# A change to a kernel

A Trainium2 kernel in raw Bass. Each change is traced through the code before it is run; then its result is given, and at the end why.

## The inputs

From the reference program:

~~~python
D_MODEL = 1024
BATCH = 1
SEQ = 1024
DEPTH = 1
DEC_BATCH = 8
DEC_SEQ = 1
PAST_LEN = 4096
PAGE_SIZE = 128
N_META = 16
SSD_HEADS = 8
SSD_HEAD_DIM = 64
SSD_WIDTH = SSD_HEADS * SSD_HEAD_DIM
SSD_GROUPS = 2
D_STATE = 64
CONV_W = 4
CONV_DIM = SSD_WIDTH + 2 * SSD_GROUPS * D_STATE
SSD_CHUNK = 128
MLA_HEADS = 8
QK_NOPE = 64
QK_ROPE = 32
QK_DIM = QK_NOPE + QK_ROPE
V_DIM = 64
MLA_WIDTH = MLA_HEADS * V_DIM
Q_LORA = 384
KV_LORA = 256
ROPE_THETA = 10000.0
Q_BLOCK = 128
ATTN_SCALE = QK_DIM ** -0.5
D_FF = -(-8 * D_MODEL // (3 * 256)) * 256
EPS = 1e-6
IN_COLS = SSD_WIDTH + CONV_DIM + SSD_HEADS + Q_LORA + KV_LORA + QK_ROPE
IN_SPLITS = (SSD_WIDTH, SSD_WIDTH + CONV_DIM, SSD_WIDTH + CONV_DIM + SSD_HEADS,
             SSD_WIDTH + CONV_DIM + SSD_HEADS + Q_LORA, IN_COLS - QK_ROPE)
kernel_name = 'hybrid_ssd_mla_meta_decoder_step'
~~~

The reference program's inputs, by name, type and shape:

~~~text
x_prompt: float32 [1, 1024, 1024]
x_sample: float32 [8, 1, 1024]
cache_kv_latent: float32 [1, 320, 128, 256]
cache_k_rope: float32 [1, 320, 128, 32]
state_conv: float32 [1, 8, 3, 768]
state_ssm: float32 [1, 8, 8, 64, 64]
page_table: int32 [8, 32]
meta_tokens: float32 [16, 1024]
attn_norm_g: float32 [1, 1024]
w_in: float32 [1, 1024, 1960]
conv_w: float32 [1, 4, 768]
conv_b: float32 [1, 768]
dt_bias: float32 [1, 8]
a_log: float32 [1, 8]
d_skip: float32 [1, 8]
ssd_norm_g: float32 [1, 512]
q_norm_g: float32 [1, 384]
w_uq: float32 [1, 384, 768]
kv_norm_g: float32 [1, 256]
w_ukv: float32 [1, 256, 1024]
q_head_g_nope: float32 [1, 64]
q_head_g_rope: float32 [1, 16]
k_head_g_nope: float32 [1, 64]
k_head_g_rope: float32 [1, 16]
mla_out_g: float32 [1, 512]
w_out: float32 [1, 1024, 1024]
ffn_norm_g: float32 [1, 1024]
w_gate: float32 [1, 1024, 2816]
w_up: float32 [1, 1024, 2816]
w_down: float32 [1, 2816, 1024]
~~~

## The kernel

This version passes the check below. Parts that the changes do not touch are left out, as marked.

~~~python
import math
from contextlib import ExitStack
import concourse.bass as bass
from concourse import mybir
F32 = mybir.dt.float32
F32R = mybir.dt.float32r
I32 = mybir.dt.int32
ALU = mybir.AluOpType
ACT = mybir.ActivationFunctionType
AXX = mybir.AxisListType.X
RMAX = bass.bass_isa.ReduceOp.max
ds = bass.ds
# ... lines 13 to 70 left out
def tiles_block(nc, a, s, regions, loads):
# ... lines 72 to 79 left out
    ps = ctx.enter_context(nc.psum_tensor("t_ps", [P, 8, 512], F32))
# ... lines 81 to 138 left out
    LAST = NT
# ... lines 140 to 156 left out
    yd_ready yo_ready yo_taken yd_taken y_done y_squared y_rstd y_normed st_ready state_done stout_ready stout_copied""".split()
    S = {n: sem(n) for n in names}
# ... lines 159 to 162 left out
    def after(eng, name, n):
        if n > 0:
            eng.wait_ge(S[name], n)
# ... lines 166 to 183 left out
    def _(sp):
# ... lines 185 to 299 left out
        for t in range(1, NT + 1):
# ... lines 301 to 305 left out
            data("y_normed", t)
# ... lines 307 to 317 left out
        data("y_normed", LAST + 1)
# ... lines 319 to 327 left out
    def _(pool):
# ... lines 329 to 371 left out
            pool_steps(pool, pool.tensor_tensor(out=stq[0:R, H:2 * H], in0=stq[0:R, H:2 * H],
                                                in1=stq[0:R, 4 * H:4 * H + 1].to_broadcast([R, H]), op=ALU.add))
            out(rstd(stq[0:R, 3 * H:4 * H], stq[0:R, H:2 * H]), "k_rstd")
            pool.wait_ge(S["q_sums"], t + 1)
            out(rstd(stq[0:R, 2 * H:3 * H], stq[0:R, 0:H]), "q_rstd")
        def mask_c(t):
            R = rows(t)
            pool.wait_ge(S["conv_silu"], t + 1)
            after(pool, "yo_ready", t)
            out(pool.tensor_tensor(out=cz[:, :, 0:R], in0=bc(conv[:, CT - 1, 0:R], SG, 1), in1=gmask[:, :, 0:R],
                                   op=ALU.mult), "cz_ready")
        def decayed(t):
            C = chunk(t)
            pool.wait_ge(S["seg_exp"], t + 1)
            pool.wait_ge(S["cb_taken"], t + 1)
            for g in range(SG):
                own = seg[t % 2][0:C, 4 * g:4 * g + 4, 0:C]
                ins = pool.tensor_tensor(out=own, in0=own, in1=bc(cbm[0:C, g, 0:C], 4, 1), op=ALU.mult)
            out(ins, "att_ready")
        def weighted(t):
            C = chunk(t)
            pool.wait_ge(S["xdt_ready"], t + 1)
            if t == 0:
                pool.wait_ge(S["dec_done"], 1)
            out(pool.tensor_tensor(out=by_head(xw[0:C, :], SP_), in0=by_head(xdt[0:C, :], SP_),
                                   in1=bc(dts[0:C, DEC, t, :], SP_, 2), op=ALU.mult), "xw_ready")
            pool.wait_ge(S["xs_copied"], t + 1)
            after(pool, "y_done", t)
            out(pool.tensor_tensor(out=by_head(dx[0:C, :], SP_), in0=by_head(xs[0:C, :], SP_),
                                   in1=bc(d_skip[0:C, :], SP_, 2), op=ALU.mult), "dx_ready")
        def y_norm(t):
            C = chunk(t)
            pool.wait_ge(S["y_squared"], t + 1)
            out(rstd(sty[0:C, 2:4], sty[0:C, 0:2]), "y_rstd")
        pool_steps(pool, pool.memset(ident[:, :], 0.0))
        pool_steps(pool, pool.affine_select(out=ident[:, :], in_=ident[:, :], compare_op=ALU.not_equal, fill=1.0,
                                            base=0, pattern=[[-1, P]], channel_multiplier=1))
        pool.memset(mhalf[:, :], -0.5)
        pool_steps(pool, pool.memset(eps[:, :], EPS))
        norm_x(0)
        pool.memset(ones[:, :], 1.0)
        pool_steps(pool, pool.memset(upper[:, :], 1.0))
        pool.affine_select(out=upper[:, :], in_=upper[:, :], compare_op=ALU.is_ge, fill=0.0, base=0,
                           pattern=[[1, P]], channel_multiplier=-1)
        pool.memset(dts[:, DTZ, :, :], 0.0)
        pool_steps(pool, pool.memset(dts[:, V, :, :], 0.0))
        out(pool.memset(junk_kr[:, :], 0.0), "consts")
        norm_x(1)
        latent_rstd(0)
        rope_key(0)
        for t in range(NT + 1):
            if t + 2 <= LAST:
                norm_x(t + 2)
            if t < LAST:
                latent_rstd(t + 1)
                rope_key(t + 1)
            if t == LAST:
                pool.wait_ge(S["kv_ready"], LAST + 1)
                out(pool.memset(raw[0][:, :, 0:3], 0.0), "halo_clear")
            rope_queries(t)
            head_rstd(t)
        pool.wait_ge(S["kvu_ready"], LAST + 1)
        pool.memset(state[:, :], 0.0)
        pool_steps(pool, pool.memset(gmask[:, :, :], 0.0))
        pool_steps(pool, pool.memset(gmask[0:SN, 0, :], 1.0))
        out(pool.memset(gmask[SN:P, 1, :], 1.0), "masks")
# ... lines 438 to 446 stand in the diff
        y_norm(LAST)
    @block.scalar
    def _(act):
        act.preload_act_table_set("natural_log_exp_and_others")
        act.dma_start(attn_g[:, :], a["attn_norm_g"].rearrange("o (k p) -> p (o k)", p=P)).then_inc(gain_loaded, 16)
        def copy(dst, src, name):
            out(act.activation(dst, src, ACT.Copy), name)
        def square_x(t):
            R = rows(t)
            act.wait_ge(x_loaded[t % 2], 16 * (t // 2 + 1))
            if t == 0:
                act.wait_ge(sample_loaded, 16)
            after(act, "x_normed", t)
            after(act, "q_sums", t - 2)
            out(act.activation(junk[0:R, :], x[t % 2][0:R, :], ACT.Square, scale=D ** -0.5,
                               accum_out=stx[0:R, 0:1]), "x_squared")
        def high_rows(t):
            R = rows(t)
            if t >= 3:
                act.wait_ge(xT_stored, 32 * (t - 2))
            for j in range(2):
                act.wait_ge(S[f"xT_ready{j}"], t + 1)
                copy(high_x(t)[:, 4 * j:4 * j + 4, 0:R], turned(j, 4, R), f"xh_done{j}")
        def high_w1(kd):
            act.wait_ge(weights[kd], 16)
            out(act.activation(w1_hi[:, kd, :], w1_raw[:, kd, :], ACT.Copy, scale=attn_g[:, kd:kd + 1]), "w1_hi")
        def high_w2(kd):
            act.wait_ge(weights[kd], 32)
            if kd == BEFORE:
                act.wait_ge(S["kv_ready"], LAST + 1)
            out(act.activation(w2_hi(kd), w2_raw[:, kd, :], ACT.Copy, scale=attn_g[:, kd:kd + 1]), "w2_hi")
        def square_queries(t):
            R = rows(t)
            act.wait_ge(S["dq_ready"], t + 1)
            after(act, "cl_normed", t)
            out(act.activation(junk_cl[0:R, 0:QL], ps[0:R, 2, SH:N_DQ], ACT.Square, scale=QL ** -0.5, accum_out=stc[0:R, 0:1]),
                "dq_squared")
        def square_latents(t):
            R = rows(t)
            act.wait_ge(S["kv_ready"], t + 1)
            out(act.activation(junk_cl[0:R, QL:QL + KL], ps[0:R, 3, 0:KL], ACT.Square, scale=KL ** -0.5, accum_out=stc[0:R, 1:2]),
                "kv_squared")
            after(act, "kr_done", t)
            copy(krc[0:R, :], ps[0:R, 3, KL:N_KV], "kr_taken")
        def high_latents(t):
            R = rows(t)
            for j, n in ((0, 4), (1, 1)):
                act.wait_ge(S[f"clT_ready{j}"], t + 1)
                copy(clh[:, 4 * j:4 * j + n, 0:R], turned(j, n, R), f"clh_done{j}")
        def copy_keys(t):
            R = rows(t)
            free(act, "kT", t)
            for j, b in ((0, 4), (1, 5)):
                act.wait_ge(S[f"kT_ready{j}"], t + 1)
                copy(kT[:, 4 * j:4 * j + 4, 0:R], ps[0:QK, b, 0:4 * R].rearrange("p (h r) -> p h r", r=R), f"kT_copied{j}")
        def copy_queries(t):
            R = rows(t)
            act.wait_ge(S["q_ready"], t + 1)
            if t == 1:
                act.wait_ge(odd_qk, 32)
            copy(q[0:R, :, :].rearrange("p (b h) d -> p b (h d)", b=2), ps[0:R, 4:6, 0:4 * QK], "q_copied")
        def copy_values(t):
            R = rows(t)
            act.wait_ge(S["kvu_ready"], t + 1)
            act.wait_ge(S["x_squared"], min(t + 3, LAST + 1))
            up = ps[0:R, 6:8, :].rearrange("p b (h d) -> p b h d", d=NOPE + VD)
# ... lines 513 to 570 left out
        def square_y(t):
            C = chunk(t)
            act.wait_ge(S["y_done"], t + 1)
            w = SW // SG
            for g in range(SG):
                ins = act.activation(junk_y[0:C, g * w:(g + 1) * w], y[0:C, g * w:(g + 1) * w], ACT.Square,
                                     scale=w ** -0.5, accum_out=sty[0:C, g:g + 1])
            out(ins, "y_squared")
# ... lines 579 to 587 left out
            flat = lambda i, d=dts: d[:, i, :, :].rearrange("p t h -> p (t h)")
            act.wait_ge(S["acs_ready"], 1)
            act.activation(flat(ACS), ps[:, 3, 0:n], ACT.Copy)
            act.activation(flat(EACS), ps[:, 3, 0:n], ACT.Exp)
            out(act.activation(flat(DLAST), ps[:, 3, n:2 * n], ACT.Exp), "acs_taken")
        def decays():
            n = (NT + 1) * SH
            flat = lambda i, d: d[:, i, :, :].rearrange("p t h -> p (t h)")
            act.wait_ge(S["acsT_ready"], 1)
            copy(acsT[:, :], ps[0:n, 1, 3 * P:4 * P], "acsT_copied")
            act.wait_ge(S["din_done"], 1)
            out(act.activation(flat(DEC, dts), flat(DIN, dtt), ACT.Exp), "dec_done")
        square_x(0)
        square_x(1)
        high_rows(0)
        act.wait_ge(gain_loaded, 16)
        for kd in range(KD):
            high_w1(kd)
            if kd == 0:
                high_rows(1)
        square_queries(0)
        square_latents(0)
        act.wait_ge(up_loaded, 32)
        act.wait_ge(smalls, 16 * 10)
        for n in range(KQ):
            out(act.activation(uq_hi[:, n, :], uq_raw[:, n, :], ACT.Copy, scale=qn_g[:, n:n + 1]), "uq_hi")
        high_latents(0)
        for n in range(KV):
            copy(ukv_hi[:, n, :], ukv_raw[:, n, :], "ukv_hi")
        for t in range(NT + 1):
            if t > 0:
                high_latents(t)
            if t + 2 <= LAST:
                square_x(t + 2)
            if 1 <= t < 1 + BEFORE:
                high_w2(t - 1)
            if t < LAST:
                square_queries(t + 1)
                square_latents(t + 1)
            else:
                cumulative()
                copy_z(0)
            if t > 0:
                copy_keys(t - 1)
            if t + 2 <= LAST:
                high_rows(t + 2)
            if t == LAST - 1:
                for kd in range(BEFORE, KD):
                    high_w2(kd)
            copy_queries(t)
            if t == LAST - 1:
                steps_from()
            if t == LAST:
                decays()
            copy_values(t)
            if t == LAST - 1:
                act.wait_ge(S["dt_w"], 1)
                out(act.activation(dtt[:, LN, :, :], dtt[:, W, :, :], ACT.Ln), "dt_ln")
            square_heads(t)
        act.wait_ge(S["sconv_ready"], 1)
        turned_taps = ps[:, 3, P:P + CT * N_TAPS].rearrange("p (c r) -> p c r", c=CT)
        act.activation(sT[:, :, 0:CW0], turned_taps[:, :, 0:CW0], ACT.Copy)
        out(act.activation(sT[:, :, CW0:N_TAPS], turned_taps[:, :, CW0:N_TAPS], ACT.Copy, scale=0.5), "sconv_copied")
        copy_xbc(0)
        keep_raw(0)
        copy_keys(LAST)
# ... lines 654 to 666 stand in the diff
                tanh_conv(t + 1)
                copy_z(t + 1)
                exp_seg(t + 1)
        square_y(LAST)
        act.preload_act_table_set("natural_log_exp_and_others")
        act.wait_ge(S["stout_ready"], 1)
        copy(stout[:, :, :], ps[:, 5, 0:2 * P].rearrange("p (b n) -> p b n", b=2), "stout_copied")
    @block.vector
    def _(dve):
        def norm_x(t):
            R = rows(t)
            dve.wait_ge(S["x_rstd"], t + 1)
            out(dve.tensor_scalar(x[t % 2][0:R, :], x[t % 2][0:R, :], stx[0:R, 2:3], None, ALU.mult), "x_normed")
        def low_rows(t):
            R = rows(t)
            for j in range(2):
                dve.wait_ge(S[f"xh_done{j}"], t + 1)
                out(dve.tensor_tensor(out=low_x(t)[:, 4 * j:4 * j + 4, 0:R], in0=turned(j, 4, R),
                                      in1=high_x(t)[:, 4 * j:4 * j + 4, 0:R].bitcast(F32), op=ALU.subtract), f"xl_done{j}")
        def low_w1(kd):
            dve.wait_ge(S["w1_hi"], kd + 1)
            out(dve.scalar_tensor_tensor(out=w1_lo[:, kd, :], in0=w1_raw[:, kd, :], scalar=attn_g[:, kd:kd + 1],
                                         in1=w1_hi[:, kd, :].bitcast(F32), op0=ALU.mult, op1=ALU.subtract), "w1_lo")
        def low_w2(kd):
            dve.wait_ge(S["w2_hi"], kd + 1)
            out(dve.scalar_tensor_tensor(out=w2_lo[:, kd, :], in0=w2_raw[:, kd, :], scalar=attn_g[:, kd:kd + 1],
                                         in1=w2_hi(kd).bitcast(F32), op0=ALU.mult, op1=ALU.subtract), "w2_lo")
        def take_steps(t):
            R = rows(t)
            dve.wait_ge(S["dq_squared"], t + 1)
            out(dve.tensor_tensor(out=dts[0:R, V, t, :], in0=ps[0:R, 2, 0:SH], in1=dt_b[0:R, :], op=ALU.add), "dt_taken")
        def norm_latents(t):
            R = rows(t)
            dve.wait_ge(S["cl_rstd"], t + 1)
            dve.tensor_scalar(cq[0:R, :], ps[0:R, 2, SH:N_DQ], stc[0:R, 2:3], None, ALU.mult)
            free(dve, "lat", t)
            dve.wait_ge(S["kr_taken"], t + 1)
            out(dve.scalar_tensor_tensor(out=lat[0:R, :], in0=ps[0:R, 3, 0:KL], scalar=stc[0:R, 3:4], in1=kvn_g[0:R, :],
                                         op0=ALU.mult, op1=ALU.mult), "cl_normed")
        def low_latents(t):
            R = rows(t)
            for j, n in ((0, 4), (1, 1)):
                dve.wait_ge(S[f"clh_done{j}"], t + 1)
                out(dve.tensor_tensor(out=cll[:, 4 * j:4 * j + n, 0:R], in0=turned(j, n, R),
                                      in1=clh[:, 4 * j:4 * j + n, 0:R].bitcast(F32), op=ALU.subtract), f"cll_done{j}")
        def keep_queries(t):
            R = rows(t)
            free(dve, "qT", t)
            for j, b in ((0, 6), (1, 7)):
                dve.wait_ge(S[f"qT_ready{j}"], t + 1)
                out(dve.tensor_scalar(qT[:, 4 * j:4 * j + 4, 0:R], ps[0:QK, b, 0:4 * R].rearrange("p (h r) -> p h r", r=R),
                                      gqk[:, 0:1], None, ALU.mult), f"qT_copied{j}")
        def head_sums(t):
            R = rows(t)
            dve.wait_ge(S["kn_squared"], t + 1)
            out(dve.tensor_reduce(stq[0:R, H:2 * H], ksq[0:R, :, :], AXX, ALU.add), "k_sums")
            dve.wait_ge(S["q_squared"], t + 1)
            out(dve.tensor_reduce(stq[0:R, 0:H], qsq[0:R, :, :], AXX, ALU.add), "q_sums")
        def norm_heads(t):
            R = rows(t)
            dve.wait_ge(S["k_rstd"], t + 1)
            dve.wait_ge(S["v_copied"], t + 1)
            if t == 1:
                dve.wait_ge(odd_qk, 32)
            out(dve.tensor_tensor(out=k[0:R, :, 0:NOPE].rearrange("p (b h) d -> p b h d", b=2),
                                  in0=ps[0:R, 6:8, :].rearrange("p b (h d) -> p b h d", d=NOPE + VD)[:, :, :, 0:NOPE],
# ... lines 733 to 741 left out
                dve.wait_ge(S[f"qT_copied{j}"], LAST + 1)
            dve.wait_ge(S["halo_clear"], 1)
            dve.wait_ge(S["sconv_copied"], 1)
            dve.wait_ge(S["raw_copied1"], 1)
            states = sT[:, :, 0:CW0].rearrange("p c (b k) -> p c b k", k=3)
            for kk in range(4):
                tap = bc(conv_w[:, :, kk], META, 2), bc(conv_w[:, :, kk], NS, 2)
                srcs = raw[0][:, :, kk:kk + META], raw[0][:, :, 3 + META:3 + ODD] if kk == 3 else states[:, :, :, kk]
                for lo, hi, w, src in zip((0, META), (META, ODD), tap, srcs):
                    dst = summed[:, :, lo:hi] if kk == 0 else ex[:, :, lo:hi]
                    ins = dve.tensor_tensor(out=dst, in0=src, in1=w, op=ALU.mult)
                dve_steps(dve, ins)
                more = bc(conv_b, ODD, 2) if kk == 0 else ex[:, :, 0:ODD]
                ins = dve.tensor_tensor(out=summed[:, :, 0:ODD], in0=summed[:, :, 0:ODD], in1=more, op=ALU.add)
                if kk < 3:
                    dve_steps(dve, ins)
            out(ins, "conv_done")
            out(dve.tensor_copy(raw[0][:, :, P:P + 3], raw[0][:, :, META:META + 3]), "halo_done")
        def convolve(t):
            dve.wait_ge(S["tap_done"], t)
            for kk in range(1, 4):
                for j in range(CT):
                    ins = dve.scalar_tensor_tensor(out=summed[:, j, :], in0=raw[t % 2][:, j, kk:kk + P],
                                                   scalar=conv_w[:, j, kk:kk + 1], in1=summed[:, j, :],
                                                   op0=ALU.mult, op1=ALU.add)
                if kk < 3:
                    dve_steps(dve, ins)
            out(ins, "conv_done")
        def gate(dst, tanh, src):
            return dve.scalar_tensor_tensor(out=dst, in0=tanh, scalar=1.0, in1=src, op0=ALU.add, op1=ALU.mult)
        def silu_conv(t):
            R = rows(t)
            dve.wait_ge(S["conv_tanh"], t + 1)
            out(gate(conv[:, :, 0:R], ex[:, :, 0:R], summed[:, :, 0:R]), "conv_silu")
        def silu_z(t):
            R = rows(t)
            dve.wait_ge(S["z_tanh"], t + 1)
            out(gate(z[t % 2][0:R, :], zex[0:R, :], z[t % 2][0:R, :]), "z_silu")
        def steps_from():
            dve.wait_ge(S["dt_exp"], 1)
            dve_steps(dve, dve.tensor_scalar(dtt[:, W, :, :], dtt[:, U, :, :], 1.0, None, ALU.add))
            out(dve.scalar_tensor_tensor(out=dtt[:, W1, :, :], in0=dtt[:, W, :, :], scalar=-1.0, in1=dtt[:, U, :, :],
                                         op0=ALU.add, op1=ALU.subtract), "dt_w")
        def steps_done():
            dve.wait_ge(S["dt_ln"], 1)
            dve.wait_ge(S["dt_w"], 1)
            dve.tensor_tensor(out=dtt[:, LN, :, :], in0=dtt[:, LN, :, :], in1=dtt[:, W1, :, :], op=ALU.subtract)
            dve_steps(dve, dve.tensor_scalar(dts[:, V, :, :], dts[:, V, :, :], 0.0, None, ALU.max))
            dve_steps(dve, dve.tensor_tensor(out=dts[:, DT, :, :], in0=dts[:, V, :, :], in1=dtt[:, LN, :, :], op=ALU.add))
            dve.wait_ge(S["a_exp"], 1)
            for dst, src, R in ((dta_s[:, :], dts[0:ODD, DT, 0, :], ODD), (dts[0:META, DTZ, 0, :], dts[0:META, DT, 0, :], META)):
                dve.scalar_tensor_tensor(out=dst, in0=src, scalar=-1.0, in1=neg_a[0:R, :], op0=ALU.mult, op1=ALU.mult)
            out(dve.scalar_tensor_tensor(out=dts[:, DTZ, 1:, :], in0=dts[:, DT, 1:, :], scalar=-1.0, in1=bc(neg_a[:, :], NT, 1),
                                         op0=ALU.mult, op1=ALU.mult), "dt_done")
        def decays():
            n = (NT + 1) * SH
            flat = lambda i, d=dts: d[:, i, :, :].rearrange("p t h -> p (t h)")
            dve.wait_ge(S["acs_taken"], 1)
            out(dve.tensor_tensor(out=flat(DIN, dtt), in0=ps[:, 3, n:2 * n], in1=flat(ACS), op=ALU.subtract), "din_done")
        def segments(t):
            C = chunk(t)
            dve.wait_ge(acs_spread[t % 2], 16 * (t // 2 + 1))
            for h in range(SH):
                own = seg[t % 2][0:C, h, 0:C]
                ins = dve.tensor_scalar(own, own, dts[0:C, ACS, t, h:h + 1], 0.0, ALU.subtract, ALU.min)
            out(ins, "seg_done")
        def outputs(t):
            C = chunk(t)
            dve.wait_ge(S["yo_ready"], t + 1)
            out(dve.tensor_tensor(out=by_head(y[0:C, :], SP_), in0=by_head(ps[0:C, 5, :], SP_),
                                  in1=bc(dts[0:C, EACS, t, :], SP_, 2), op=ALU.mult), "yo_taken")
            dve.wait_ge(S["yo_taken"], t + 1)
            out(dve.tensor_tensor(out=y[0:C, :], in0=y[0:C, :], in1=ps[0:C, 4, :], op=ALU.add), "yd_taken")
            dve.wait_ge(S["yd_taken"], t + 1)
            dve.wait_ge(S["dx_ready"], t + 1)
            dve_steps(dve, dve.tensor_tensor(out=y[0:C, :], in0=y[0:C, :], in1=dx[0:C, :], op=ALU.add))
            dve.wait_ge(S["z_silu"], t + 1)
            out(dve.tensor_tensor(out=y[0:C, :], in0=y[0:C, :], in1=z[t % 2][0:C, :], op=ALU.mult), "y_done")
        def norm_y(t):
            C = chunk(t)
            dve.wait_ge(S["y_rstd"], t + 1)
            if t > 1:
                dve.wait_ge(stored[("ys", "ys1")[t % 2]], t // 2 * 16)
            w = SW // SG
            for g in range(SG):
                ins = dve.tensor_scalar(ys[t % 2][0:C, g * w:(g + 1) * w], y[0:C, g * w:(g + 1) * w], sty[0:C, 2 + g:3 + g],
                                        None, ALU.mult)
            out(ins, "y_normed")
        def carry(t):
            half = [slice(0, SN), slice(SN, P)]
            dve.wait_ge(S["yo_ready"], t + 1)
            for g in range(SG):
                ins = dve.tensor_tensor(out=by_head(state[half[g], :], SP_), in0=by_head(state[half[g], :], SP_),
                                        in1=bc(dts[half[g], DLAST, t, 4 * g:4 * g + 4], SP_, 2), op=ALU.mult)
            dve_steps(dve, ins)
            dve.wait_ge(S["st_ready"], t + 1)
            for g in range(SG):
                ins = dve.tensor_tensor(out=state[half[g], :], in0=state[half[g], :],
                                        in1=ps[half[g], 4, 256 * g:256 * (g + 1)], op=ALU.add)
            out(ins, "state_done")
        def scaled(t):
            C = chunk(t)
            dve.wait_ge(S["xs_copied"], t + 1)
            after(dve, "xw_ready", t)
            out(dve.tensor_tensor(out=by_head(xdt[0:C, :], SP_), in0=by_head(xs[0:C, :], SP_),
                                  in1=bc(dts[0:C, DT, t, :], SP_, 2), op=ALU.mult), "xdt_ready")
        def masked(t):
            C = chunk(t)
            dve.wait_ge(S["cb_ready"], t + 1)
            out(dve.tensor_tensor(out=cbm[0:C, :, 0:C], in0=ps[0:C, 5, 2 * P:2 * P + 2 * C].rearrange("p (g i) -> p g i", g=SG),
                                  in1=bc(upper[0:C, 0:C], SG, 1), op=ALU.mult), "cb_taken")
        norm_x(0)
        norm_x(1)
        low_rows(0)
        dve.wait_ge(gain_loaded, 16)
        for kd in range(KD):
            low_w1(kd)
            if kd == 0:
                low_rows(1)
        dve.wait_ge(smalls, 16 * 10)
        dve.wait_ge(S["consts"], 1)
        out(dve.tensor_tensor(out=gqk[:, :], in0=gqk[:, :], in1=gk[:, :], op=ALU.mult), "gains")
        dve.wait_ge(S["gains"], 1)
        take_steps(0)
        norm_latents(0)
        for n in range(KQ):
            dve.wait_ge(S["uq_hi"], n + 1)
            out(dve.scalar_tensor_tensor(out=uq_lo[:, n, :], in0=uq_raw[:, n, :], scalar=qn_g[:, n:n + 1],
                                         in1=uq_hi[:, n, :].bitcast(F32), op0=ALU.mult, op1=ALU.subtract), "uq_lo")
        low_latents(0)
        for n in range(KV):
            dve.wait_ge(S["ukv_hi"], n + 1)
            out(dve.tensor_tensor(out=ukv_lo[:, n, :], in0=ukv_raw[:, n, :], in1=ukv_hi[:, n, :].bitcast(F32), op=ALU.subtract),
                "ukv_lo")
        for t in range(NT + 1):
            if t > 0:
                low_latents(t)
            if t + 2 <= LAST:
                norm_x(t + 2)
            if 1 <= t < 1 + BEFORE:
                low_w2(t - 1)
            if t < LAST:
                take_steps(t + 1)
                norm_latents(t + 1)
            else:
                steps_done()
                decays()
            if t > 0:
                keep_queries(t - 1)
            if t + 2 <= LAST:
                low_rows(t + 2)
            if t == LAST - 1:
                for kd in range(BEFORE, KD):
                    low_w2(kd)
                steps_from()
            head_sums(t)
            norm_heads(t)
        silu_z(0)
        keep_queries(LAST)
        convolve_first()
        silu_conv(0)
        segments(0)
# ... lines 904 to 914 stand in the diff
                silu_conv(t + 1)
        outputs(LAST)
        carry(LAST)
        norm_y(LAST)
    @block.tensor
    def _(pe):
        def product(dst, lhsT, rhs, name):
            for n, (l, r) in enumerate(zip(lhsT, rhs)):
                ins = pe.matmul(dst, l, r, start=(n == 0), stop=(n == len(lhsT) - 1))
            if name:
                out(ins, name)
        def split_product(dst, hi, lo, w_hi, w_lo, name, before=None):
            for n in range(len(hi)):
                if before:
                    before(n)
                for l, r in ((hi[n], w_hi[n]), (hi[n], w_lo[n]), (lo[n], w_hi[n])):
                    ins = pe.matmul(dst, l, r, start=(n == 0 and l is hi[n] and r is w_hi[n]),
                                    stop=(n == len(hi) - 1 and l is lo[n]))
            if name:
                out(ins, name)
        def turn(dst, srcs, name):
            for d, src in zip(dst, srcs):
                ins = pe.transpose(d, src, ident[0:src.shape[0], 0:src.shape[0]])
            out(ins, name)
        def stationary(t):
            R = rows(t)
            return [high_x(t)[:, kd, 0:R] for kd in range(KD)], [low_x(t)[:, kd, 0:R] for kd in range(KD)]
        def turn_x(t):
            R = rows(t)
            pe.wait_ge(S["x_normed"], t + 1)
            for j in range(2):
                after(pe, f"xl_done{j}", t)
                after(pe, f"cll_done{j}", t - 1)
                turn([ps[:, j, n * R:(n + 1) * R] for n in range(4)],
                     [x[t % 2][0:R, kd * P:(kd + 1) * P] for kd in range(4 * j, 4 * j + 4)], f"xT_ready{j}")
        def project_queries(t):
            R = rows(t)
            for j in range(2):
                pe.wait_ge(S[f"xl_done{j}"], t + 1)
            after(pe, "cl_normed", t)
            after(pe, "dt_taken", t)
            split_product(ps[0:R, 2, 0:N_DQ], *stationary(t), [w1_hi[:, kd, 0:N_DQ] for kd in range(KD)],
                          [w1_lo[:, kd, 0:N_DQ] for kd in range(KD)], "dq_ready")
        def project_latents(t):
            R = rows(t)
            after(pe, "cl_normed", t)
            after(pe, "kr_taken", t)
            split_product(ps[0:R, 3, 0:N_KV], *stationary(t), [w1_hi[:, kd, N_DQ:N_A] for kd in range(KD)],
                          [w1_lo[:, kd, N_DQ:N_A] for kd in range(KD)], "kv_ready")
        def turn_latents(t):
            R = rows(t)
            pe.wait_ge(S["cl_normed"], t + 1)
            for j in range(2):
                after(pe, f"xl_done{j}", min(t + 2, LAST + 1))
            turn([ps[:, 0, n * R:(n + 1) * R] for n in range(4)],
                 [cq[0:R, n * P:(n + 1) * P] for n in range(3)] + [lat[0:R, 0:P]], "clT_ready0")
            turn([ps[:, 1, 0:R]], [lat[0:R, P:2 * P]], "clT_ready1")
        def up_queries(t):
            R = rows(t)
            for j in range(2):
                pe.wait_ge(S[f"cll_done{j}"], t + 1)
                after(pe, f"kT_copied{j}", t)
            if t == 0:
                pe.wait_ge(S["uq_lo"], KQ)
            w = 4 * QK
            for b in range(2):
# ... lines 981 to 992 left out
                              [ukv_lo[:, n, b * 512:(b + 1) * 512] for n in range(KV)], "kvu_ready" if b else None)
        def turn_heads(t):
            R = rows(t)
            pe.wait_ge(S["k_normed"], t + 1)
            pe.wait_ge(S["q_copied"], t + 1)
            for j, b in ((0, 4), (1, 5)):
                turn([ps[0:QK, b, n * R:(n + 1) * R] for n in range(4)],
                     [k[0:R, 4 * j + n, :] for n in range(4)], f"kT_ready{j}")
            pe.wait_ge(S["q_normed"], t + 1)
            for j, b in ((0, 6), (1, 7)):
                turn([ps[0:QK, b, n * R:(n + 1) * R] for n in range(4)],
                     [q[0:R, 4 * j + n, :] for n in range(4)], f"qT_ready{j}")
        def project_xbc(t):
            R = rows(t)
            if t == 0:
                for j in range(2):
                    pe.wait_ge(S[f"cll_done{j}"], LAST + 1)
                pe.wait_ge(S["w2_lo"], KD)
                pe.wait_ge(S["acsT_copied"], 1)
            else:
                pe.wait_ge(xT_loaded[t % 2], 32 * ((t + 1) // 2))
                pe.wait_ge(S["xbc_copied"], t)
                pe.wait_ge(S["raw_copied1"], t)
            for b, lo, hi in ((0, SW, SW + 512), (1, SW + 512, N_B)):
                split_product(ps[0:R, b, 0:hi - lo], *stationary(t), [w2_hi(kd)[:, lo:hi] for kd in range(KD)],
                              [w2_lo[:, kd, lo:hi] for kd in range(KD)], "xbc_ready" if b else None)
        def project_z(t):
            R = rows(t)
            if t == 0:
                pe.wait_ge(S["cl_normed"], LAST + 1)
                pe.wait_ge(S["dt_taken"], LAST + 1)
            else:
                pe.wait_ge(S["xs_copied"], t)
            split_product(ps[0:R, 2, :], *stationary(t), [w2_hi(kd)[:, 0:SW] for kd in range(KD)],
                          [w2_lo[:, kd, 0:SW] for kd in range(KD)], "z_ready",
                          (lambda kd: pe.wait_ge(S["w2_lo"], kd + 1)) if t == 0 else None)
        def turn_xbc(t):
            R = rows(t)
            pe.wait_ge(S["xbc_copied"], t + 1)
            after(pe, "raw_copied0", t)
            if t == 0:
                pe.wait_ge(S["sconv_copied"], 1)
            turn([ps[:, 3, n * R:(n + 1) * R] for n in range(4)], [xbcn[0:R, n * P:(n + 1) * P] for n in range(4)], "xbcT_ready0")
            turn([ps[:, 1, 256 + n * R:256 + (n + 1) * R] for n in range(2)],
                 [xbcn[0:R, n * P:(n + 1) * P] for n in range(4, CT)], "xbcT_ready1")
        def state_in(t):
            C = chunk(t)
            pe.wait_ge(S["xw_ready"], t + 1)
            pe.wait_ge(S["yd_taken"], t + 1)
            product(ps[:, 4, :], [bn[0:C, 0:P]], [xw[0:C, :]], "st_ready")
        def turn_conv(t):
            R = rows(t)
            pe.wait_ge(S["conv_silu"], t + 1)
            pe.wait_ge(S["z_tanh"], t + 1)
            turn([ps[0:R, 2, n * P:(n + 1) * P] for n in range(4)], [conv[:, n, 0:R] for n in range(4)], "xs_ready")
            after(pe, "yo_taken", t)
            nb = 2 if t == 0 else 1
            if t == 0:
                pe.wait_ge(S["din_done"], 1)
            turn([ps[0:R, 5, n * P:(n + 1) * P] for n in range(nb)], [conv[:, 4 + n, 0:R] for n in range(nb)], "bT_ready")
        def outer(t):
            C = chunk(t)
            pe.wait_ge(S["cz_ready"], t + 1)
            pe.wait_ge(S["bn_copied"], t + 1)
            product(ps[0:C, 5, 2 * P:2 * P + 2 * C], [conv[:, 4, 0:C]], [cz[:, :, 0:C]], "cb_ready")
        def scan_outputs(t):
# ... lines 1059 to 1069 stand in the diff
        turn_x(0)
        turn_x(1)
        for j in range(2):
            pe.wait_ge(S[f"xl_done{j}"], 1)
        hi, lo = stationary(0)
        for kd in range(KD):
            pe.wait_ge(S["w1_lo"], kd + 1)
            for bank, c0, c1, name in ((2, 0, N_DQ, "dq_ready"), (3, N_DQ, N_A, "kv_ready")):
                for l, r in ((hi, w1_hi), (hi, w1_lo), (lo, w1_hi)):
                    ins = pe.matmul(ps[0:ODD, bank, 0:c1 - c0], l[kd], r[:, kd, c0:c1],
                                    start=(kd == 0 and l is hi and r is w1_hi), stop=(kd == KD - 1 and l is lo))
                if kd == KD - 1:
                    out(ins, name)
        n = (NT + 1) * SH
        for t in range(NT + 1):
            turn_latents(t)
            if t < LAST:
                project_queries(t + 1)
                project_latents(t + 1)
            else:
                project_z(0)
                pe.wait_ge(S["dt_done"], 1)
                flat = dts[:, DTZ, :, :].rearrange("p t h -> p (t h)")
                product(ps[:, 3, 0:n], [upper[:, :]], [flat], None)
                product(ps[:, 3, n:2 * n], [ones[:, :]], [flat], "acs_ready")
            if t > 0:
                turn_heads(t - 1)
            if t + 2 <= LAST:
                turn_x(t + 2)
            up_queries(t)
            if t == LAST:
                pe.wait_ge(S["acs_taken"], 1)
                pe.wait_ge(S["cll_done1"], LAST + 1)
                turn([ps[0:n, 1, 3 * P:4 * P]], [dts[:, ACS, :, :].rearrange("p t h -> p (t h)")], "acsT_ready")
            up_latents(t)
        pe.wait_ge(taps_loaded, 16 * 5)
        pe.wait_ge(S["din_done"], 1)
        turn([ps[:, 3, P + n * N_TAPS:P + (n + 1) * N_TAPS] for n in range(CT)],
             [sconv[:, n * P:(n + 1) * P] for n in range(CT)], "sconv_ready")
        project_xbc(0)
        turn_xbc(0)
        turn_heads(LAST)
# ... lines 1112 to 1123 stand in the diff
        state_in(LAST)
        pe.wait_ge(S["state_done"], LAST + 1)
        pe.wait_ge(S["yo_taken"], LAST + 1)
        turn([ps[:, 5, n * P:(n + 1) * P] for n in range(2)], [state[:, n * P:(n + 1) * P] for n in range(2)], "stout_ready")
    ctx.close()
    nc.clear_and_free_semaphores(sems)
    nc.all_engine_barrier()
GP = 4
NG = NPG // GP
class Regions:
    def __init__(self, nc, ctx):
        self.nc = nc
        self.wide = self.arena(ctx, "wide", 2 * H * T)
        self.n_lo, self.w_lo = self.wide.part(0, H * T), self.wide.part(H * T, H * T)
    def arena(self, ctx, name, size):
        ctx.enter_context(self.nc.sbuf_tensor("r_" + name, [P, size], F32))
        return Arena(self.nc, self.nc.sbuf_base - 4 * size, size)
    def add(self, nc, ctx):
        self.n_hi = self.arena(ctx, "n_hi", KD * (SEQ + NS))
        self.w_hi = self.arena(ctx, "w_hi", KM * D)
        self.rows = self.arena(ctx, "rows", 2 * KD * P)
        sb = lambda name, shape: ctx.enter_context(nc.sbuf_tensor("r_" + name, shape, F32))
        self.mix_g, self.ffn_g, self.mhalf, self.eps = sb("mix_g", [P, KM]), sb("ffn_g", [P, KD]), sb("mhalf", [P, 2]), sb("eps", [P, 2])
        self.ident = self.w_lo.views(KM * D)("ident", [P, P])
class Arena:
    def __init__(self, nc, base, size):
        self.nc, self.base, self.size = nc, base, size
    def part(self, at, size):
        return Arena(self.nc, self.base + 4 * at, size)
    def views(self, at=0):
        def view(name, shape, dt=F32):
            nonlocal at
            begin, at = at, at + (math.prod(shape[1:]) + 7) // 8 * 8
            assert at <= self.size, (name, at, self.size)
            return self.nc.alloc_sbuf_tensor_at(name, shape, dt, offset=self.base + 4 * begin)
        return view
class QkvLoads:
    EARLY = 5
    def __init__(self, nc, ctx, s, regions):
        self.s = s
        self.q, self.k = regions.n_lo.views()("a_q", [QK, H, T]), regions.w_lo.views()("a_k", [QK, H, T])
        size = 4 * (NT + 1) * H * VD
        self.v = nc.alloc_sbuf_tensor_at("a_v", [P, NT + 1, H * VD], F32, offset=nc.sbuf_top // 32 * 32 - size)
        sem = lambda name: ctx.enter_context(nc.semaphore(name))
        self.loaded = [sem(f"a_loaded{t}") for t in range(5)]
        self.stored = {n: sem("t_stored_" + n) for n in "ys ys1 lat kr qT kT v".split()}
        self.last_stored = sem("t_last_stored")
        self.load_of = [0, 1, 2, 3, 3] + [4] * (NT - 4)
        self.counts = [3 * 16 * self.load_of.count(i) for i in range(5)]
    def slot(self, t):
        return NT - t
    def load(self, sp, t):
        cols = slice(t * P, min(T, (t + 1) * P))
        n = cols.stop - cols.start
        done = self.loaded[self.load_of[t]]
        sp.dma_start(self.k[:, :, cols], self.s["kT"][:, :, cols].rearrange("h d t -> d h t")).then_inc(done, 16)
        sp.dma_start(self.q[:, :, cols], self.s["qT"][:, :, cols].rearrange("h d t -> d h t")).then_inc(done, 16)
        sp.dma_start(self.v[0:n, self.slot(t), :], self.s["v"][cols, :]).then_inc(done, 16)
class OutWeights:
    def __init__(self, nc, ctx, regions):
        sem = lambda name: ctx.enter_context(nc.semaphore("w_" + name))
        self.raw = regions.w_lo.views()("w_raw", [P, KM, D])
        self.hi, self.lo = regions.w_hi.views()("w_hi", [P, KM, D], F32R), regions.w_lo.views()("w_lo", [P, KM, D], F32R)
        rows = regions.rows.views()
        self.ys = [rows(f"m_ys{i}", [P, SW]) for i in range(2)]
# ... lines 1189 to 1562 left out
class Decode:
# ... lines 1564 to 1589 left out
    dec_done xd_done u_done h1_done hc_done sy_done y_gated y_squared y_rstd y_normed m_saved""".split()
        self.S = {n: sem(n) for n in names}
# ... lines 1592 to 1643 left out
        S, ps, ssq, sraw, rs, steps = self.S, self.ps, self.ssq[p], self.sraw[p], self.rs, self.dve_steps
# ... lines 1645 to 1684 left out
        S, steps, row = self.S, self.dve_steps, lambda i: self.mg[:, i, :]
# ... lines 1686 to 1734 left out
def samples_block(nc, a, s, pages, regions, weights, d):
# ... lines 1736 to 1766 left out
    S, pool_steps, dve_steps = d.S, d.pool_steps, d.dve_steps
# ... lines 1768 to 1770 left out
    def after(eng, name, n):
        if not (isinstance(n, int) and n <= 0):
            eng.wait_ge(S[name], n)
    @block.sync
    def _(sp):
# ... lines 1776 to 1807 left out
        sp.wait_ge(S["y_normed"], 1)
# ... lines 1809 to 1948 left out
    def _(dve):
# ... lines 1950 to 2016 left out
        for g in range(NG):
# ... lines 2018 to 2023 left out
            if g == 5:
# ... lines 2025 to 2029 left out
                out(ins, "y_normed")
# ... lines 2031 to 2137 left out
    LAST = NT
# ... lines 2139 to 2152 left out
    S = {x: sem(x) for x in names}
# ... lines 2154 to 2157 left out
    def after(eng, name, count):
        if count > 0:
            eng.wait_ge(S[name], count)
# ... lines 2161 to 2421 left out
    S = {x: sem(x) for x in names}
# ... lines 2423 to 2697 left out
~~~

## The check

Each version is built for the chip and then run in the instruction-level simulator with its race detector on. The run must end, and the outputs must be finite and agree with the reference within bounds. A version can fail by a data race, a semaphore race, a deadlock, NaN or inf, wrong values, a read of memory that it has not written, or a refusal by the build. The simulator fills memory that was never written with NaN and refuses most reads of bytes that still belong to an earlier tile.

## Change 1, to the kernel above

~~~diff
--- before.py
+++ after.py
@@ -438,9 +438,11 @@
         pool.wait_ge(S["masks"], 1)
         mask_c(0)
         for t in range(NT + 1):
-            if t >= 1:
+            if 1 <= t < LAST:
                 y_norm(t - 1)
             decayed(t)
+            if t == LAST:
+                y_norm(t - 1)
             weighted(t)
             if t < LAST:
                 mask_c(t + 1)
@@ -654,13 +656,15 @@
         tanh_conv(0)
         exp_seg(0)
         for t in range(NT + 1):
-            if t >= 1:
+            if 1 <= t < LAST:
                 square_y(t - 1)
             if t == 1:
                 act.wait_ge(odd_stored, 16 * 5)
             if t < LAST:
                 copy_xbc(t + 1)
             copy_xs(t)
+            if t == LAST:
+                square_y(t - 1)
             if t < LAST:
                 keep_raw(t + 1)
                 first_tap(t + 1)
@@ -904,11 +908,16 @@
         for t in range(NT + 1):
             if t >= 1:
                 outputs(t - 1)
+            if 1 <= t < LAST:
                 silu_z(t)
                 norm_y(t - 1)
                 carry(t - 1)
             scaled(t)
             masked(t)
+            if t == LAST:
+                carry(t - 1)
+                silu_z(t)
+                norm_y(t - 1)
             if t < LAST:
                 convolve(t + 1)
                 segments(t + 1)
@@ -1059,11 +1068,11 @@
             C = chunk(t)
             pe.wait_ge(S["att_ready"], t + 1)
             pe.wait_ge(S["xdt_ready"], t + 1)
-            after(pe, "state_done", t)
             for h in range(SH):
                 product(ps[0:C, 4, h * SP_:(h + 1) * SP_], [seg[t % 2][0:C, h, 0:C]], [xdt[0:C, h * SP_:(h + 1) * SP_]],
                         "yd_ready" if h == SH - 1 else None)
             pe.wait_ge(S["cb_taken"], t + 1)
+            after(pe, "state_done", t)
             for g in range(SG):
                 product(ps[0:C, 5, 256 * g:256 * (g + 1)], [cz[:, g, 0:C]], [state[:, :]], "yo_ready" if g else None)
         pe.wait_ge(S["consts"], 1)
@@ -1112,12 +1121,14 @@
         for t in range(NT + 1):
             if t < LAST:
                 project_xbc(t + 1)
-            if t >= 1:
+            if 1 <= t < LAST:
                 state_in(t - 1)
             turn_conv(t)
             if t < LAST:
                 turn_xbc(t + 1)
             outer(t)
+            if t == LAST:
+                state_in(t - 1)
             if t < LAST:
                 project_z(t + 1)
             scan_outputs(t)
~~~

### Trace

1. The hunks in order.
 - Pool loop: at t = LAST, `y_norm(t - 1)` moves from before `decayed(t)` to after it. It touches sty, y_squared and y_rstd.
 - ACT loop: at t = LAST, `square_y(t - 1)` moves after `copy_xs(t)`. It touches y, junk_y, sty, y_done and y_squared.
 - DVE loop: at t = LAST, `silu_z`, `norm_y(t-1)` and `carry(t-1)` move after `scaled(t)` and `masked(t)`, with carry first. It touches z, ys, state, bank 4, st_ready, state_done, xdt_ready and cb_taken.
 - PE `scan_outputs`: `after(pe, "state_done", t)` moves from before the eight bank 4 products to just before the bank 5 products that read state.
 - PE loop: at t = LAST, `state_in(t - 1)` moves from before `turn_conv(t)` to after `outer(t)`. It touches bn, xw, bank 4 and st_ready.

2. Sizes. T is 16 + 1024 = 1040, so the loads cover nine chunks with NT = 8 and LAST = 8. The changed trip is t = 8, and the moved functions there act on chunk 7. Trips 1 to 7 differ only by the moved state_done wait. No operand shape or memory size changes.

3. Does the last trip deadlock on the printed lines? At t = 8 DVE runs outputs(7), which needs yo_ready 8, yd_taken 8 and dx_ready 8; all come from trip 7 or from DVE itself. scaled(8) needs xs_copied 9. ACT reaches copy_xs(8) without square_y(7) in front, and PE gives xs_ready 9 in turn_conv(8) after yo_taken 8. masked(8) needs cb_ready 9 from outer(8), which needs bn_copied 9. Then state_in(7) needs xw_ready 8 and yd_taken 8, both available. carry(7) gets st_ready 8, and state_done 8 lets scan_outputs(8) finish. No cycle is printed. The body of copy_xs is left out, so any st_ready wait inside it is unknown.

4. Pool, ACT and the norm path. square_y(7) waits for y_done 8 and increments y_squared to 8. y_norm(7) then gives y_rstd 8, and norm_y(7) reads y and sty. outputs(8), which rewrites y, comes after norm_y(7) on DVE. square_y(8) waits for y_done 9, and its sty writes therefore follow norm_y(7). silu_z(8) still precedes outputs(8), which waits for z_silu 9. This part of the move is consistent.

5. Trips 1 to 7 with the later state_done wait. scan_outputs(t) now writes bank 4 once att_ready t+1 and xdt_ready t+1 are met. Is carry(t-1), which reads `ps[half[g], 4, ...]`, finished by then? DVE runs carry(t-1) and then scaled(t), whose completion is xdt_ready t+1. The Trainium skill's PSUM page gives VectorE a strict FIFO queue, and its VectorE page adds a pipeline flush after every op. Moreover masked(t) follows, and att_ready needs its cb_taken. The state read by the bank 5 products still sits behind state_done t. For t = 4, carry(3) precedes xdt_ready 5. `xdt_ready` therefore covers the removed wait on these trips.

6. Trip 8, bank 4. PE order is outer(8), state_in(7), scan_outputs(8). state_in(7) writes all 512 columns of bank 4 and signals st_ready 8. Next, scan_outputs(8) waits for att_ready 9 and xdt_ready 9, then writes `ps[0:C, 4, h * SP_:...]`. Which of those counts follows carry(7)? xdt_ready 9 comes from scaled(8), now ahead of carry(7). att_ready 9 comes from decayed(8), which waits for seg_exp 9 and cb_taken 9. cb_taken 9 comes from masked(8), also ahead of carry(7). seg_exp 9 belongs to exp_seg(8), called at the end of ACT trip 7.

7. So nothing holds the eight products of chunk 8 until carry(7) has done `in1=ps[half[g], 4, 256 * g:256 * (g + 1)]`. The only wait on state_done 8 now stands after them. PE may overwrite bank 4 before or during DVE's read. The Trainium skill's PSUM page makes a TensorE write beside a VectorE access on one bank and quadrant a collision error, and asks for a semaphore guard by bank. This is an unordered pair of accesses on every run, though it may or may not overlap in time.

8. Trip 8, xw. state_in(7) reads `xw[0:C, :]` holding chunk 7. Pool's weighted(8) rewrites xw after xdt_ready 9. Before the change, xdt_ready 9 stood behind carry(7), which waits for st_ready 8, so the read was over. Now Pool passes decayed(8) (cb_taken 9, hence cb_ready 9 from outer(8)), y_norm(7) (y_squared 8) and xdt_ready 9. None of these follows state_in(7), which PE issues after outer(8). The completion of outer(8) says nothing about a later matmul. This is a second unordered pair: a Pool write against a PE read.

9. Trip 8, bn. state_in reads `bn[0:C, 0:P]`, with no parity index. outer(8) waits for bn_copied 9 and state_in(7) now follows it, so bn has already received the copy for chunk 8 when chunk 7's state is formed. Here the write is ordered before the read through bn_copied 9, so it is not a race; it pairs chunk 8's B with chunk 7's xw. The state passed on and the stored final state would be finite and wrong. If the unseen copy waits for st_ready 8 instead, the result would be a hang at outer(8). The printed lines do not show such a wait, and the old order needed none because bT_ready 9 already followed state_in(7) on PE.

10. Remaining: state_in(8) waits for xw_ready 9 and yd_taken 9, and carry(8) follows outputs(8), both unchanged. The scan_outputs(8) bank 5 products wait for state_done 8 and cb_taken 9, so the state and cb reads hold.

11. Weighing. Two unordered pairs, on bank 4 and on xw, exist in trip 8 regardless of schedule, and a race detector meets them during the run. The stale-chunk use of bn is also certain on the printed lines, but it shows only when outputs are compared. A hang depends on an unprinted wait. The forecast is a data race in the last trip: bank 4 products of chunk 8, or weighted(8) on xw, against chunk 7's state update.

Verdict before the run: it fails with a data race (chance of passing: 3 in 100).

### Result

The version failed with a data race.

~~~text
PsumBankConflict: PSUM bank conflict (core 0): PE WRITE(t_ps) and the earlier DVE READ(t_ps) both use PSUM bank 4, partitions 0-31, and nothing orders them: the earlier instruction is DVE instruction #507 and engine PE is only synchronized with DVE instructions through #504.
Prior Instruction I-2496 : DVE TensorTensor wait:S[t_st_ready]>=8 out=[dt.float32@t_state_92_set:[[256, 64], [1, 256]]] in=[dt.float32@t_state_92_set:[[256, 64], [1, 256]], dt.float32@t_ps_set+2048:[[4096, 64], [1, 256]]] op=AluOpType.add 
Current Instruction I-4711 :  PE Matmult wait:S[t_xdt_ready]>=9 out=[dt.float32@t_ps_set+2048:[[4096, 128], [1, 64]]] in=[dt.float32@t_xdt_95_set:[[512, 128], [1, 64]], dt.float32@t_seg0_82_set:[[1024, 128], [1, 128]]] start_tensor_calc=True stop_tensor_calc=True tile_size=(128, 128) tile_position=(0, 0) 
~~~

## Trying a fix

Step 7 found it: DVE #507 is `carry(7)`'s bank 4 read, I-4711 the first chunk 8 product, and `xdt_ready` 9 reaches only #504. Trip 8 needs `state_done` 8 first; steps 8 and 9 require `state_in(7)` before `turn_conv(8)`, since a wait alone leaves `bn` overwritten.

~~~diff
--- before.py
+++ after.py
@@ -1069,4 +1069,6 @@
             pe.wait_ge(S["att_ready"], t + 1)
             pe.wait_ge(S["xdt_ready"], t + 1)
+            if t == LAST:
+                pe.wait_ge(S["state_done"], t)
             for h in range(SH):
                 product(ps[0:C, 4, h * SP_:(h + 1) * SP_], [seg[t % 2][0:C, h, 0:C]], [xdt[0:C, h * SP_:(h + 1) * SP_]],
@@ -1122,5 +1124,5 @@
             if t < LAST:
                 project_xbc(t + 1)
-            if 1 <= t < LAST:
+            if t >= 1:
                 state_in(t - 1)
             turn_conv(t)
@@ -1128,6 +1130,4 @@
                 turn_xbc(t + 1)
             outer(t)
-            if t == LAST:
-                state_in(t - 1)
             if t < LAST:
                 project_z(t + 1)
~~~

`state_done` 8 puts `carry(7)` before the bank 4 products. `state_in(7)` precedes `bT_ready` 9 and `outer(8)`, so `bn` holds chunk 7 and `weighted(8)` follows through `cb_taken` 9. No cycle arises: `masked(8)` needs only `outer(8)`, ahead of the new wait. The remaining risk is `copy_xs(8)`, no longer behind `y_done` 8, whose left-out waits must protect `xs`; the failing run likely passed that point, so a pass is probable. Chance of passing: 88 in 100.

The patched version failed with a data race.

~~~text
RaceCondition: Single-core race (core 0)
WRITE(t_y_89) without proper synchronization with prior op READ(t_y_89) which is DVE instruction #510, but this WRITE is only synchronized with DVE instructions through #508.
Prior Instruction I-2502 : DVE TensorScalarPtr wait:S[t_stored_ys1]>=48 out=[dt.float32@t_ys1_70_set:[[512, 128], [1, 256]]] in=[dt.float32@t_y_89_set:[[512, 128], [1, 256]], dt.float32@t_sty_set+2:[[4, 128], [1, 1]]] op0=AluOpType.mult reverse0=False op1=AluOpType.bypass reverse1=False apply_transpose=False is_tensor_scalar_addr=False is_scalar_tensor_tensor=False is_tensor_tensor_scan=False negate_second_output=False 
[cut]
~~~

### A second try, on top of the first

The first fault is gone; another that it hid now shows. DVE #510, waiting for `t_stored_ys1` 48, is `norm_y(7)` reading `y`. The message is cut before the writer, but the only printed writer of `y` that comes next is `outputs(8)` on DVE. Its `yo_ready` 9 follows `state_done` 8 of `carry(7)`, which fits the credit through #508. `norm_y(7)` comes after that increment. Formerly `carry(7)` stood between the two and its step and semaphore waits ordered them; the change's `carry(t - 1)` ahead of `norm_y(t - 1)` removed that. The check does not credit bare queue order here. A repair can make `outputs(t)` wait for `y_normed` t before its first write. Swapping the calls back would put the state update behind `norm_y(t - 1)` again.

~~~diff
--- before.py
+++ after.py
@@ -813,4 +813,5 @@
             C = chunk(t)
             dve.wait_ge(S["yo_ready"], t + 1)
+            after(dve, "y_normed", t)
             out(dve.tensor_tensor(out=by_head(y[0:C, :], SP_), in0=by_head(ps[0:C, 5, :], SP_),
                                   in1=bc(dts[0:C, EACS, t, :], SP_, 2), op=ALU.mult), "yo_taken")
~~~

`y_normed` 8 comes from the second of `norm_y(7)`'s two instructions, so both reads of `y` precede the write. Each `norm_y` increments once and stands before the next `outputs`, so the wait cannot deadlock. Through `y_done` 9 it also orders the later `sty` writes of `square_y(8)` and `y_norm(8)`. The risk left is another ordering that the old `carry(7)` supplied in the tail; the printed accesses show none. Chance of passing: 88 in 100.

The patched version passed the check.

The run confirms both orders, `state_done` 8 and `y_normed` t, for the check; the patched version was not run on a chip. It cures the faults but gives up overlapping chunk 8's bank 4 products with `carry(7)`, and the late `state_in(7)`. That hunk was not tested alone, and its `bn` reason guesses at a left-out copy. "`xdt_ready` 9 reaches only #504" is false: it reaches `scaled(8)`, #503; `att_ready` 9 reaches #504.

## Why change 1 failed

The deciding rule, in the first message and on the Trainium skill's PSUM page, is that TensorE and VectorE accesses to one bank and quadrant must be ordered. Before the change, `state_done` stood ahead of the products, and `carry(7)` ahead of `scaled(8)`. In trips 1 to 7 the second order still holds.

The second fault has its own rule: for this check, a DVE read of `y` must be ordered by a wait or an explicit drain before a later DVE write. Queue order alone is not credited. The old `carry(7)` supplied that order. DVE takes its instructions in queue order, and no run here shows that a chip would meet this second fault, so the `y_normed` wait may only satisfy the check.

A chip is exposed to the bank 4 fault: on overlap that page gives a collision error and wrong reads, and without overlap an early overwrite would still corrupt the state sum.

The trace in hindsight. The forecast was right. Steps 6 and 7 decided it.

Some side statements are false, and none changes the forecast. Step 2 says that the moved functions act on chunk 7, but `silu_z(t)` moves too and acts on chunk 8. Step 3 places `xs_ready` 9 after `yo_taken` 8, but `turn_conv` issues the `xs_ready` transposes before `after(pe, "yo_taken", t)`. Only the `bT_ready` transposes stand behind that wait, and `outputs(7)` meets it. Step 4's "This part of the move is consistent" rests on DVE issue order between `norm_y(7)` and `outputs(8)`. The run of the first try refuted it for the check.

Step 11 calls the stale use of `bn` certain on the printed lines, but the copy that writes `bn` is left out. Its count of two unordered pairs also misses `norm_y(7)` and `outputs(8)`, which the check found unordered.

Steps 3 and 9 rested on left-out copy bodies. The failing product comes after `outer(8)` and `state_in(7)` on PE, and the read had met `st_ready` 8, so the feared hang is excluded.

The xw race of step 8 and the bn mismatch of step 9 are likely, but no run showed them. The patched version has neither, since `state_in(7)` again precedes `turn_conv(8)` and `outer(8)`.

To carry over. When a consumer is moved behind the instructions whose semaphores other engines wait on, recheck every wait that covered its reads only through queue order. Do this above all when the explicit wait, here `state_done`, is moved past a write to the same PSUM bank in the same change. Recheck also the pairs on its own engine that it used to separate, here `norm_y(7)` and `outputs(8)`.
